# A change to a kernel

A Trainium2 kernel in raw Bass. Each change is traced through the code before it is run; then its result is given, and at the end why.

## The inputs

From the reference program:

~~~python
D_MODEL = 2048
BATCH = 1
SEQ = 256
DEPTH = 1
MIX_WIDTH = D_MODEL
GLA_HEADS = 4
GLA_DV = MIX_WIDTH // 2 // GLA_HEADS
GLA_DK = GLA_DV // 2
GLA_GATE_RANK = 16
GLA_GATE_TAU = 16.0
GLA_CHUNK = 64
DIL_HEADS = 8
DIL_DH = (MIX_WIDTH - GLA_HEADS * GLA_DV) // DIL_HEADS
DIL_PATTERNS = ((128, 1), (512, 4), (2048, 16))
DIL_BLOCK = 128
REL_BUCKETS = 32
REL_MAX_DIST = 2048
FFN_HIDDEN = -(-8 * D_MODEL // (3 * 256)) * 256
RMS_EPS = 1e-6
NEG_INF = -1e30
SPLIT_SIZES = (
    GLA_HEADS * GLA_DK,
    GLA_HEADS * GLA_DK,
    GLA_HEADS * GLA_DV,
    GLA_HEADS * GLA_DV,
    GLA_GATE_RANK,
    DIL_HEADS * DIL_DH,
    DIL_HEADS * DIL_DH,
    DIL_HEADS * DIL_DH,
)
N_IN = sum(SPLIT_SIZES)
DEPTH_2 = 2
RET_HEADS = 4
RET_HEAD_DIM = D_MODEL // 2 // RET_HEADS
RET_WIDTH = RET_HEADS * RET_HEAD_DIM
CONV_WIDTH = D_MODEL - RET_WIDTH
CONV_K = 3
RET_CHUNK = 128
EVEN_IN = 4 * RET_WIDTH + 4 * CONV_WIDTH
ATTN_HEAD_DIM = 64
ATTN_KV_HEADS = ATTN_Q_HEADS // 8
def setup_inputs(seed=0):
    out = dict(first_inputs(seed))
    for name, value in second_inputs(seed + 1).items():
        if name != "x":
            out[name + "_2"] = value
    return out
def setup_inputs(seed=0):
    import zlib
    import numpy as np
    out = dict(_drawn_inputs(seed))
    spreads = {}
    factors = {'gla_onorm_g': 5.053,
     'q_norm_g': 8.0,
     'k_norm_g': 8.0,
     'norm2_g': 3.307,
     'ev_norm_w_2': 3.147,
     'od_norm_w_2': 8.0,
     'od_q_norm_w_2': 8.0,
     'od_k_norm_w_2': 8.0,
     'od_sinks_2': 118.665}
    for name, (base, spread) in spreads.items():
        noise = np.random.default_rng([zlib.crc32(name.encode()), seed]).standard_normal(out[name].shape)
        drawn = base * np.exp(spread * noise) if base else spread * noise
        out[name] = __import__('jax').numpy.asarray(drawn.astype(out[name].dtype))
    for name, factor in factors.items():
        out[name] = (out[name] * factor).astype(out[name].dtype)
    return out
~~~

## The kernel

This version passes the check below. Parts that the changes do not touch are left out, as marked.

~~~python
from contextlib import ExitStack
import numpy as np
import concourse.bass as bass
from concourse import mybir
S, D = 256, 2048
KT = D // 128
NR, NS, LEAD = 4, 3, 2
SINGLE = 8
UW = 1024
COLS = {}
def columns():
    at = 0
    for name, n in (("ident", 128), ("n1", 16), ("n2", 16), ("nev", 16), ("nod", 16), ("on", 2), ("qg", 4),
                    ("kg", 4), ("gb", 4), ("cw", 24), ("sink", 32), ("qn2", 64), ("kn2", 64), ("tril", 128),
                    ("band", 384), ("evcos", 256), ("evsin", 256), ("odcos", 128), ("odsin", 128), ("one", 1)):
        COLS[name] = (at, at + n)
        at += n
    return at
NSMALL = columns()
XPARTS = ((0, 1), (1, 2), (2, 4), (4, 6), (6, 8), (8, 12), (12, 16))
XPIECES = ((0, 1), (1, 2)) + tuple((kt, kt + 2) for kt in range(2, KT, 2))
NORMS = ("n1", "n2", "nev", "nod")
# ... lines 23 to 75 left out
    for kind, j in (("oq", 0), ("oq", 1), ("og", 0), ("oq", 2), ("og", 1), ("oq", 3), ("og", 2), ("og", 3)):
# ... lines 77 to 100 left out
EMPTIED_BY_DVE = ("vb", "va", "add", "up", "cu")
WORK = {"cut": (1.06, 1.22, 0), "xsplit": (.9, .9, 0), "sq": (1.65, 0, 0), "norm": (0, 2.4, 0),
# ... lines 103 to 105 left out
        "gret": (1.27, 0, 0), "cc": (1.27, 0, 0), "cb": (1.27, 0, 0), "cg": (1.27, 1.2, 0), "up": (0, 1.5, 0),
        "hturn": (0, 1.78, 0), "hmix": (.63, .69, 0), "add": (0, 1.3, 0), "xturn": (.95, .96, .45),
        "mix": (.6, .69, .45), "cmix": (.63, .69, 0), "cg_mul": (0, .69, 0), "conv": (0, 1.35, 0),
        "cu": (0, 1.45, 0), "aqk": (0, 1.35, .4), "aexp": (1.3, 0, 0), "apt": (.49, 0, .33), "apv": (0, 0, .62),
        "aw": (0, .4, 0), "afin": (0, 1.45, 0), "turn": (0, .75, 0),
        "xsent": (.95, .9, 0), "msent": (.85, .8, 0), "g_gate": (0, .7, .4), "g_min": (0, .7, 0), "g_e": (1.06, 1.1, 0),
        "g_ln": (1.06, 0, 0), "g_g": (0, 1.2, 0), "g_scan": (0, 1.2, 0), "g_l": (0, 1.9, 0), "g_ek": (.63, 0, 0),
        "g_eb": (1.06, 0, 0), "g_en": (1.06, 0, 0), "g_ei": (.63, 0, 0), "g_kd": (0, .7, 0), "g_kq": (0, 3.1, 0),
        "g_kturn": (.6, 0, .45), "g_at": (0, .7, .9), "g_state": (0, .7, .9), "g_o": (1.2, 0, 1.3),
# ... lines 115 to 121 stand in the diff
class Plan:
    def __init__(self, blocks, units):
        self.order, self.said, self.there, self.norms, self.emptied = [], set(), {}, 0, set()
        self.lanes = {"first": [], "att": [], "fin": [], "post": []}
        self.pause = dict.fromkeys(self.lanes, 0)
        self.now, self.through, self.end = 0.0, {"act": 0.0, "dve": 0.0}, {}
        self.turns, self.own, self.place, self.before = [], 0, {}, {}
# ... lines 129 to 131 left out
    def say(self, *p):
        assert p not in self.said, p
        self.said.add(p)
        self.order.append(p)
        act, dve, pe = WORK.get(p[0], (0, 0, 0))
        if p[:2] == ("move", "qk"):
            act, dve = 2.06, 0
        self.now += pe
        if p[0] in ("cut", "cg", "hmix", "xturn", "mix", "cmix", "xsplit", "xsent", "msent"):
            self.work("act", act)
            self.through["dve"] = max(self.through["dve"], self.through["act"])
            self.work("dve", dve)
        else:
            self.work("act", act)
            self.work("dve", dve)
        self.end[p] = max(self.through[x] for x, n in (("act", act), ("dve", dve)) if n) if act + dve else self.now
        if p[0] in ("xturn", "mix", "hmix", "cmix", "xsent", "msent"):
            for i in range(2):
                self.there[(p[1], p[2] + i)] = p
        if p[0] == "xsplit":
            for kt in range(p[2], p[3]):
                self.there[(p[1], kt)] = p
        if p[0] == "norm":
            self.norms += 1
        if p[0] in ("oq_turn", "oapt", "oqk"):
            self.ring += [p] * (3 if p[0] == "oqk" else 1)
        if p[0] in EMPTIED_BY_ACT + EMPTIED_BY_DVE:
            self.emptied.add(p[-1])
# ... lines 160 to 167 left out
    def made(self, *p):
        for _ in range(6):
            if self.end[p] <= self.now:
                break
            yield 1
# ... lines 173 to 203 left out
        say, units = self.say, self.units
# ... lines 205 to 236 left out
        for lo, hi in XPIECES:
# ... lines 238 to 250 left out
        say, kind, a = self.say, b.done[0], b.done[1:]
# ... lines 252 to 293 left out
        elif kind in ("va", "sr", "gate", "rv", "cc", "cb"):
# ... lines 295 to 372 left out
        self.before[p] = there[-ring] if len(there) >= ring else None
# ... lines 374 to 377 left out
        while self.before[p] and self.before[p] not in self.said:
# ... lines 379 to 417 left out
    def dilated(self):
        self.say("bias_load", 0)
        self.say("bias_load", 1)
        yield 2
        yield from self.dilated_heads()
# ... lines 423 to 429 stand in the diff
    def od_quad(self, g):
        say = self.say
        yield from self.free(3)
        yield from self.room("dve", 1.0)
        say("oqk", g)
        yield 1
        yield from self.made("oqk", g)
        yield from self.room("dve", 1.0)
        say("omax", g)
        yield 1
        yield from self.made("omax", g)
        for i in range(4):
            yield from self.room("act", .6)
            say("oexp", g, i)
            yield 2
            if i % 2:
                yield from self.made("oexp", g, i)
                yield from self.free(1)
# ... lines 448 to 456 stand in the diff
    def od_gate(self, g):
        while not any(p[:2] == ("og", g // 2) for p in self.said):
            yield 1
        yield from self.room("dve", 1.0)
        self.say("ogate", g)
        yield 1
        yield from self.turned_and_sent("msent", "M5", 2 * g, "o", g)
# ... lines 464 to 487 left out
        say = self.say
# ... lines 489 to 526 left out
        say = self.say
# ... lines 528 to 540 left out
class Once:
    def __init__(self, e):
        self.e, self.seen = e, {}
    def wait_ge(self, sem, value):
        if self.seen.get(sem.num, 0) < value:
            self.e.wait_ge(sem, value)
            self.seen[sem.num] = value
class Steps:
    def __init__(self, sem):
        self.sem, self.n = sem, 0
    def mark(self, ins):
        self.n += 1
        ins.then_inc(self.sem, 1)
        return self.sem, self.n
def program(nc, t, out):
    f32, f32r, i32 = mybir.dt.float32, mybir.dt.float32r, mybir.dt.int32
# ... lines 557 to 563 left out
    place, count = {}, {}
    for p in plan.order:
        place[p] = count.get(p[0], 0)
        count[p[0]] = place[p] + 1
    def nth(*p):
# ... lines 569 to 576 stand in the diff
            turn[p], n_act = len(turn), n_act + 1
            emptied[p] = ("act", n_act)
        elif p[0] in by_dve:
            turn[p], n_dve = len(turn), n_dve + 1
            emptied[p] = ("dve", n_dve)
        elif p[0] == "oqk":
# ... lines 583 to 591 left out
        elif p[0] in EMPTIED_BY_DVE:
# ... lines 593 to 596 left out
    opened = {p: n + 1 for n, p in enumerate(opens)}
# ... lines 598 to 604 left out
        elif p[0] in ("afin", "oqk"):
# ... lines 606 to 620 left out
    with ctx:
        def sb(name, shape, dt=f32):
            return ctx.enter_context(nc.sbuf_tensor(name, shape, dt))
        def sem(name):
            return ctx.enter_context(nc.semaphore(name))
# ... lines 626 to 634 left out
        A1 = sb("A1", [128, 6144])
# ... lines 636 to 639 left out
        PB = sb("PB", [128, 4, 384])
        st = sb("st", [128, 512])
        bias = sb("bias", [128, 1024])
# ... lines 643 to 649 left out
        s_raw = [sem(f"s_raw{i}") for i in range(NR + SINGLE // 2)]
        s_xt, s_x = [sem(f"s_xt{i}") for i in range(len(XPARTS))], [sem(f"s_x{i}") for i in range(4)]
        s_first, s_warm, s_warmed = sem("s_first"), sem("s_warm"), sem("s_warmed")
        s_n1, s_small, s_rel, s_w2, s_dec = sem("s_n1"), sem("s_small"), sem("s_rel"), sem("s_w2"), sem("s_dec")
        s_bw, s_br, s_out = sem("s_bw"), [sem("s_br0"), sem("s_br1")], sem("s_out")
        s_tail, s_added = sem("s_tail"), sem("s_added")
        s_hi, s_lo, s_mul = sem("s_hi"), sem("s_lo"), sem("s_mul")
        s_bank, s_bank_act, s_bank_dve = sem("s_bank"), sem("s_bank_act"), sem("s_bank_dve")
        s_read_act, s_read_dve = sem("s_read_act"), sem("s_read_dve")
        s_pv, s_ob_act, s_ob_dve = sem("s_pv"), sem("s_ob_act"), sem("s_ob_dve")
        s_split = sem("s_split")
        s_turn, s_sent = sem("s_turn"), sem("s_sent")
        s_send, s_fetch = [sem("s_send0"), sem("s_send1")], [sem(f"s_fetch{i}") for i in range(4)]
        s_sq, s_nsum = sem("s_sq"), sem("s_nsum")
        s_root = sem("s_root")
        s_act_step, s_dve_step, s_pool_step = sem("s_act_step"), sem("s_dve_step"), sem("s_pool_step")
        s_qk_sq, s_qk_sum, s_qk_norm = sem("s_qk_sq"), sem("s_qk_sum"), sem("s_qk_norm")
        s_max, s_exp, s_gated = sem("s_max"), sem("s_exp"), sem("s_gated")
        s_g_e, s_g_ln, s_g_one, s_g_scan, s_g_l = (sem(f"s_g_{n}") for n in ("e", "ln", "one", "scan", "l"))
        s_g_ek, s_g_eb, s_g_en, s_g_ei, s_g_kd, s_g_kq = (sem(f"s_g_{n}") for n in ("ek", "eb", "en", "ei", "kd", "kq"))
        s_g_sq, s_g_sum, s_g_n = sem("s_g_sq"), sem("s_g_sum"), sem("s_g_n")
        s_rope, s_r_sq, s_r_sum, s_r_n = sem("s_rope"), sem("s_r_sq"), sem("s_r_sum"), sem("s_r_n")
        s_on_norm, s_orope = sem("s_on_norm"), sem("s_orope")
        s_conv, s_cg, s_cmix = sem("s_conv"), sem("s_cg"), sem("s_cmix")
# ... lines 674 to 680 stand in the diff
        def C(name, a=0, b=None):
            lo, hi = COLS[name]
            return small[:, lo + a:hi if b is None else lo + b]
        ident, one = C("ident"), C("one")
        def bank(*p):
            return MB[turn[p] % 3]
        def full(*p):
            return s_bank, turn[p] + 1
# ... lines 689 to 693 left out
        def moved(*p):
            by, n = emptied[p]
            return emptied_by[by], n
# ... lines 697 to 734 left out
        mx = st[:, 80:144].rearrange("p (h t) -> p h t", t=2)
# ... lines 736 to 741 left out
        nsink = st[:, 352:384]
# ... lines 743 to 776 left out
        dec_t = bias[:, :].rearrange("p (h t) -> p h t", h=4)
        cgT = PB[:, :, 0:256]
        rO = AW[:, 0:512].rearrange("p (g d) -> p g d", d=256)
        qo = A1[:, 0:2048].rearrange("p (r h t) -> p r h t", r=2, h=4)
        ko = A1[:, 2048:3072].rearrange("p (h t) -> p h t", h=4)
        vo = A1[:, 3072:3584].rearrange("p (t n) -> p t n", t=2)
        kdup = A1[:, 3584:4608].rearrange("p (t h c d) -> p t h c d", t=2, h=4, c=2)
        so = A2[:, 0:2048].rearrange("p (r t n) -> p r t n", r=2, t=2)
        tab = {"k": A2[:, 2048:2304].rearrange("p (a k e n) -> p a k e n", a=2, k=2, e=2),
# ... lines 786 to 796 stand in the diff
            groups = 4 if x == "k" else 8
            def halves(z):
                return z[:, 0:64 * groups].rearrange("p (g e n) -> p g e n", g=groups, e=2)
            tables = [tab["k" if x == "k" else "q"][:, i, k].unsqueeze(1).to_broadcast([128, groups, 2, 32])
                      for i in range(2)]
# ... lines 802 to 923 left out
        def tensor(e):
# ... lines 925 to 930 left out
            for p in plan.order:
# ... lines 932 to 937 left out
                elif kind == "mul":
# ... lines 939 to 941 left out
                    hi, lo = acts_of(b.acts)
# ... lines 943 to 1012 left out
                elif kind == "oq_turn":
                    on.wait_ge(s_orope, nth("on_rope", *a))
# ... lines 1015 to 1018 left out
                elif kind == "bias":
                    on.wait_ge(s_rel, 48)
                    on.wait_ge(*bank_free(*p))
                    e.matmul(bank(*p)[0:8, 0:384], rel, oh, start=True, stop=True).then_inc(s_bank, 1)
# ... lines 1023 to 1040 left out
                elif kind == "oqk":
                    g, j = a[0], a[0] // 2
                    on.wait_ge(*moved("oq_turn", j, 1))
                    on.wait_ge(*moved("ok_turn", 1))
                    for i in range(3):
                        on.wait_ge(*bank_free("oqk", g, i))
                    on.wait_ge(ob_by[ob_free[p][0]], ob_free[p][1])
                    for i in (0, 2):
                        heads = [(od_bank(g, n), qo[rows_of(n), j % 2, 2 * (g % 2) + n // 2, :],
# ... lines 1050 to 1052 left out
                        for n, (o, q, k) in enumerate(heads):
                            e.matmul(o[:, 128:384], q[:, 128:256], k[:, 0:256], start=True,
                                     stop=True).then_inc(s_pv if i + n == 3 else s_bank, 1)
                elif kind == "oapt":
                    g, i = a
# ... lines 1058 to 1070 stand in the diff
                        for n in (i, i + 1):
                            e.matmul(OB[rows_of(n), 128 * i:128 * i + 256], v[:, 0, :], od_turned(n)[0],
                                     start=True, stop=False, skip_group_check=True)
                        for n in (i, i + 1):
                            last = e.matmul(OB[rows_of(n), 128 * i + 128:128 * i + 256], v[:, 1, :], od_turned(n)[1],
                                            start=False, stop=True, skip_group_check=True)
                    last.then_inc(s_pv, 1)
                elif kind == "apt":
                    on.wait_ge(s_exp, nth("aexp", *a))
                    on.wait_ge(s_small, 32)
                    on.wait_ge(*bank_free(*p))
                    L, o = prob(*a), bank(*p)
# ... lines 1083 to 1085 left out
                elif kind == "apv":
                    h = a[1]
                    on.wait_ge(*moved("apt", *a))
# ... lines 1089 to 1092 left out
                    T = turned("apt", *a)
# ... lines 1094 to 1097 left out
                    e.matmul(o1, T[:, 256:384], v[:, 1, :], start=False, stop=True).then_inc(s_pv, 1)
                elif kind == "g_gate":
                    on.wait_ge(*moved(*find("gates")))
# ... lines 1101 to 1120 left out
                elif kind == "g_state":
                    on.wait_ge(*moved("g_kturn"))
# ... lines 1123 to 1129 left out
                elif kind == "g_o":
                    k, h2 = gparts[a[0]]
                    src = (Z if k == 0 else K)[:, 0:512]
                    on.wait_ge(*moved("g_at", k))
                    on.wait_ge(ob_by[ob_free[p][0]], ob_free[p][1])
                    if k == 1:
                        on.wait_ge(*moved("g_state", h2))
# ... lines 1137 to 1143 left out
                    last.then_inc(s_pv, 1)
# ... lines 1145 to 1156 left out
                elif kind == "r_pv":
                    h = a[0]
                    on.wait_ge(*moved("r_s", h))
# ... lines 1160 to 1164 left out
                    e.matmul(OB[:, 256:512], T[:, 256:384], v[:, 1, :], start=False, stop=True).then_inc(s_pv, 1)
# ... lines 1166 to 1171 left out
        def scalar(e):
            on = Once(e)
            steps = Steps(s_act_step)
# ... lines 1175 to 1179 left out
            def copy(o, i, scale=1.0):
                return e.activation(o, i, AF.Copy, scale=scale)
# ... lines 1182 to 1185 left out
            for p in plan.order:
# ... lines 1187 to 1197 left out
                elif kind in ("xturn", "mix"):
                    hi, kt = acts_of(a[0])[0], a[1]
                    gain = gain_of(p)
                    v = bank(*p)[:, :].rearrange("p (k t) -> p k t", k=2)
                    on.wait_ge(*full(*p))
# ... lines 1203 to 1210 left out
                elif kind in ("xsent", "msent"):
                    hi, kt, gain = acts_of(a[0])[0], a[1], gain_of(p)
                    on.wait_ge(*split_free(a[0]))
                    on.wait_ge(s_small, 32)
                    if a[0] == "M5":
                        on.wait_ge(s_oprod, a[3] + 1)
                        copy(hi[:, kt:kt + 2, :], od_product(a[3]).rearrange("p (c t) -> p c t", c=2)).then_inc(s_split, 1)
# ... lines 1218 to 1222 left out
                elif kind == "xsplit":
                    on.wait_ge(s_n1, 16)
                    on.wait_ge(s_xt[[lo <= a[1] < hi for lo, hi in XPARTS].index(True)], 16)
# ... lines 1226 to 1228 left out
                elif kind == "hmix":
# ... lines 1230 to 1232 left out
                    copy(mh[:, kt:kt + 2, :], hT[:, 2 * h:2 * h + 2, :]).then_inc(s_split, 1)
                elif kind == "cmix":
                    kt, h = a[1], a[3]
                    on.wait_ge(s_cg_mul, nth("cg_mul", a[2], h))
                    on.wait_ge(*split_free("M4"))
                    copy(mh[:, kt:kt + 2, :], yc[:, 2 * h:2 * h + 2, :]).then_inc(s_split, 1)
# ... lines 1239 to 1289 left out
                elif kind == "gates":
                    on.wait_ge(*product(a[-1]))
                    copy(gaT[:, :], banks(a[-1])[0][0:32, 0:256]).then_inc(s_read_act, 1)
                elif kind == "sr":
                    on.wait_ge(*product(a[-1]))
                    on.wait_ge(s_sent, sents[last_sent("msent", "M0", 14)])
# ... lines 1296 to 1302 left out
                elif kind == "aexp":
                    which, h = a
                    L = prob(which, h)
                    on.wait_ge(s_max, nth("aqk", *a))
                    for kb, (lo, hi) in enumerate(((0, 128), (128, 384))):
                        last = e.activation(L[:, lo:hi], L[:, lo:hi], AF.Exp, bias=mx[:, h, kb:kb + 1],
                                            accum_out=sm[:, h, kb:kb + 1])
                    last.then_inc(s_exp, 1)
                elif kind == "oexp":
# ... lines 1312 to 1319 stand in the diff
                    last.then_inc(s_oexp, 1)
                elif kind == "oapt":
# ... lines 1322 to 1328 stand in the diff
                               sents[last_sent("msent", "M4", 6)])
                    copy(od_product(a[0]), OB[:, :]).then_inc(s_ob_act, 1)
                elif kind == "apt":
                    on.wait_ge(*full(*p))
                    on.wait_ge(*turned_free(*p))
                    copy(turned(*p), bank(*p)[:, 0:384]).then_inc(s_bank_act, 1)
                elif kind == "g_e":
                    on.wait_ge(s_g_e, 1)
                    s_n = steps.mark(act(E, E, AF.Exp))
                elif kind == "g_ln":
                    on.wait_ge(*s_n)
                    act(E, E, AF.Ln, bias=one).then_inc(s_g_ln, 1)
                elif kind == "g_ek":
                    on.wait_ge(s_g_l, 1)
                    act(kdT, kdT, AF.Exp, scale=1.0 / 16).then_inc(s_g_ek, 1)
                elif kind == "g_eb":
                    on.wait_ge(s_g_l, 2)
                    act(E, M, AF.Exp, scale=1.0 / 16).then_inc(s_g_eb, 1)
                elif kind == "g_en":
                    act(K, M, AF.Exp, scale=-1.0 / 16).then_inc(s_g_en, 1)
                elif kind == "g_ei":
                    act(qi, by_block(Z)[:, :, 1, :], AF.Exp, scale=1.0 / 16).then_inc(s_g_ei, 1)
                elif kind == "g_kturn":
                    on.wait_ge(*full(*p))
                    on.wait_ge(s_pv, opened[("apv", "d", 7)])
                    copy(kd, bank(*p)[:, :].rearrange("p (h d) -> p h d", h=4)).then_inc(s_bank_act, 1)
                elif kind == "g_o":
                    n = a[0]
                    on.wait_ge(s_pv, opened[p])
                    on.wait_ge(*aw_free("g_o", 0))
                    copy(gT[n], OB[:, :]).then_inc(s_ob_act, 1)
                    on.wait_ge(s_ob_act, ob_n[p])
                    on.wait_ge(*moved("g_at", 1))
# ... lines 1362 to 1373 left out
                elif kind == "gret":
                    on.wait_ge(*product(a[-1]))
                    on.wait_ge(s_sent, sents[last_sent("xsent", "X2")])
                    evacuate(sgr[:, :, 512 * a[0]:512 * a[0] + 512], a[-1], AF.Silu)
                elif kind == "r_pv":
                    h = a[0]
                    on.wait_ge(s_pv, opened[p])
                    on.wait_ge(*aw_free(*p))
                    on.wait_ge(s_g_n, 4)
                    copy(AW[:, 0:512], OB[:, :]).then_inc(s_ob_act, 1)
# ... lines 1384 to 1387 left out
                elif kind in ("cc", "cb"):
# ... lines 1389 to 1392 left out
                    elif j:
                        on.wait_ge(*left("cg", 0, j - 1))
# ... lines 1395 to 1403 left out
                elif kind in ("ok_evac", "oq_evac"):
# ... lines 1405 to 1409 left out
                    else:
                        on.wait_ge(s_dup, 2)
                        if a[0]:
                            on.wait_ge(*full("oq_turn", a[0] - 1, 1))
                    evacuate(T3, b)
                elif kind == "on_sq":
# ... lines 1416 to 1419 left out
                    else:
                        width = 512
                        on.wait_ge(*taken(find("oq_evac", a[0])[-1]))
                        on.wait_ge(s_orope, nth("on_rope", a[0] - 1 if a[0] else "k", 1))
                    on.wait_ge(*flip_free(p))
                    act(w3(W1)[:, :, 0:width], T3[:, :, 0:width], AF.Square).then_inc(s_on_sq, 1)
                elif kind == "ok_turn":
                    k = a[0]
                    on.wait_ge(*full(*p))
                    copy(ko[:, :, 128 * k:128 * k + 128],
                         bank(*p)[:, :].rearrange("p (h t) -> p h t", h=4)).then_inc(s_bank_act, 1)
                elif kind == "oq_turn":
                    j, k = a
                    on.wait_ge(*full(*p))
                    on.wait_ge(s_sent, sents[last_sent("xsent", "X3")])
                    if j >= 2:
                        on.wait_ge(s_pv, opened[("oqk", 2 * (j - 2) + 1)])
                    copy(qo[:, j % 2, :, 128 * k:128 * k + 128],
                         bank(*p)[:, :].rearrange("p (h t) -> p h t", h=4)).then_inc(s_bank_act, 1)
# ... lines 1439 to 1447 left out
        def vector(e):
            on = Once(e)
            steps = Steps(s_dve_step)
            conv_done = (s_conv, 0)
            def tt(o, a, b, op):
                return e.tensor_tensor(o, a, b, op)
            def stt(o, a, s, b, op0, op1):
                return e.scalar_tensor_tensor(out=o, in0=a, scalar=s, in1=b, op0=op0, op1=op1)
            def ts1(o, i, s, op):
                return e.tensor_scalar(o, i, s, None, op)
            def reduce(o, i, op, negate=False):
                return e.tensor_reduce(o, i, AX, op, negate=negate)
# ... lines 1460 to 1474 left out
            for p in plan.order:
# ... lines 1476 to 1574 left out
                elif kind == "hturn":
                    i, b = a
                    on.wait_ge(*taken(find("up", i)[-1]))
                    if i:
                        on.wait_ge(s_split, splits[("hmix",) + hmixes[i - 1]])
# ... lines 1580 to 1597 left out
                elif kind == "norm":
# ... lines 1599 to 1601 left out
                    reduce(nsum, ss, ALU.add).then_inc(s_nsum, 1)
# ... lines 1603 to 1612 left out
                elif kind == "add":
                    b = a[0]
                    j = blocks[b].done[1]
                    if b == len(blocks) - 1:
                        on.wait_ge(s_tail, 1)
                        c = x[:, 0, 512 * j:512 * j + 512]
                        tt(c, banks(b)[0][:, :], c, ALU.add).then_inc(s_added, 1)
# ... lines 1620 to 1633 left out
                elif kind == "qk_sum":
# ... lines 1635 to 1638 left out
                    reduce(rs[:, 0:8], AW[:, :].rearrange("p (g d) -> p g d", d=128), ALU.add).then_inc(s_qk_sum, 1)
                elif kind == "qk_root":
                    root(rs[:, 0:8], rs[:, 0:8], 8, 128, (s_qk_sum, nth(*p)))
                elif kind == "qk_norm":
                    v = W0.rearrange("p (g d) -> p g d", d=128)
                    on.wait_ge(s_root, roots[("qk_root",) + a])
                    tt(v, v, rs[:, 0:8].unsqueeze(2).to_broadcast([128, 8, 128]), ALU.mult).then_inc(s_qk_norm, 1)
# ... lines 1646 to 1662 left out
                elif kind == "gates":
                    on.wait_ge(*full(*p))
                    on.wait_ge(*taken(a[-1]))
                    tt(gaT[:, :], gaT[:, :], bank(*p)[0:32, 0:256], ALU.mult).then_inc(s_bank_dve, 1)
                elif kind == "bias":
                    on.wait_ge(*full(*p))
                    tt(rows, bank(*p)[0:8, 0:384], lnn, ALU.add).then_inc(s_bank_dve, 1)
                elif kind == "aqk":
                    which, h = a
                    L, n = prob(which, h), nth(*p)
                    on.wait_ge(*full(*p))
                    if n > 4:
                        before = [q for q in plan.order if q[0] == "aqk"][n - 5]
                        on.wait_ge(*full("apt", *before[1:]))
                    on.wait_ge(s_br[h % 2], 32 * (h // 2) + 32)
                    stt(L, bank(*p)[:, 0:384], 128 ** -0.5, bias[:, 384 * (h % 2):384 * (h % 2) + 384][:, ::-1],
                        ALU.mult, ALU.add).then_inc(s_bank_dve, 1)
                    on.wait_ge(*moved(*p))
                    reduce(mx[:, h:h + 1, 0:1], L[:, 0:128].unsqueeze(1), ALU.max, True)
                    reduce(mx[:, h:h + 1, 1:2], L[:, 128:384].unsqueeze(1), ALU.max, True).then_inc(s_max, 1)
# ... lines 1683 to 1712 stand in the diff
                    on.wait_ge(s_exp, nth("aexp", which, 2 * g + 1))
                    weight = steps.mark(e.reciprocal(ri[:, hs, :], sm[:, hs, :]))
                elif kind == "ogate":
                    g, j = a[0], a[0] // 2
                    hs = slice(4 * g, 4 * g + 4)
                    on.wait_ge(s_oexp, nth("oexp", g, 3))
                    on.wait_ge(*steps.mark(tt(sm[:, hs, :], sm[:, hs, :], es[:, hs, :], ALU.add)))
                    on.wait_ge(*steps.mark(e.reciprocal(ri[:, hs, :], sm[:, hs, :])))
# ... lines 1721 to 1723 left out
                    tt(AW[:, 512:1024].rearrange("p (t h d) -> p t h d", t=2, h=4),
# ... lines 1725 to 1727 left out
                elif kind == "afin":
                    which, g = a
                    hs = slice(2 * g, 2 * g + 2)
                    on.wait_ge(s_pv, opened[("apv", which, 2 * g + 1)])
                    on.wait_ge(*weight)
                    on.wait_ge(*aw_free(*p))
                    tt(AW[:, 0:512].rearrange("p (g d) -> p g d", d=128), OB[:, :].rearrange("p (g d) -> p g d", d=128),
                       ri[:, hs, :].rearrange("p h t -> p (h t)").unsqueeze(2).to_broadcast([128, 4, 128]),
                       ALU.mult).then_inc(s_ob_dve, 1)
                elif kind == "g_gate":
                    on.wait_ge(*full(*p))
                    on.wait_ge(s_pv, opened[("apv", "d", 7)])
# ... lines 1740 to 1744 left out
                    last.then_inc(s_bank_dve, 1)
                elif kind == "g_min":
                    on.wait_ge(*moved("g_gate", 1))
                    s_n = steps.mark(ts1(M, Z, 0.0, ALU.min))
                elif kind == "g_e":
                    on.wait_ge(*s_n)
                    stt(E, M, 2.0, Z, ALU.mult, ALU.subtract).then_inc(s_g_e, 1)
# ... lines 1752 to 1754 left out
                elif kind == "g_scan":
                    on.wait_ge(s_g_one, 1)
                    on.wait_ge(*s_n)
                    e.tensor_tensor_scan(Z, K, M, 0.0, ALU.mult, ALU.add).then_inc(s_g_scan, 1)
                elif kind == "g_l":
                    Zc = Z.rearrange("p (c t) -> p c t", t=128)
                    causal = steps.mark(e.tensor_copy(C("tril").bitcast(i32), C("tril")))
                    on.wait_ge(s_g_scan, 1)
                    on.wait_ge(s_pv, opened[("apv", "d", 7)])
                    Z0 = by_block(Z)[:, :, 0, :]
                    tt(kdT, Z0[:, :, 127:128].to_broadcast([128, 4, 128]), Z0, ALU.subtract).then_inc(s_g_l, 1)
                    tt(M.rearrange("p (c t) -> p c t", t=128), Zc, Zc[:, :, 63:64].to_broadcast([128, 8, 128]),
                       ALU.subtract).then_inc(s_g_l, 1)
                elif kind == "g_kd":
# ... lines 1769 to 1771 left out
                    tt(kdT, by_block(A2[:, 1024:2048])[:, :, 0, :], kdT, ALU.mult).then_inc(s_g_kd, 1)
                elif kind == "g_kq":
# ... lines 1774 to 1782 left out
                    stt(A2[:, 0:1024], A2[:, 0:1024], 128 ** -0.5, E, ALU.mult, ALU.mult).then_inc(s_g_kq, 1)
                elif kind == "g_at":
                    on.wait_ge(*full(*p))
# ... lines 1786 to 1789 left out
                    tt(dst.bitcast(i32).rearrange("p (h t) -> p h t", h=4),
                       bank(*p)[:, :].bitcast(i32).rearrange("p (h t) -> p h t", h=4),
                       C("tril").bitcast(i32).unsqueeze(1).to_broadcast([128, 4, 128]), ALU.bitwise_and
                       ).then_inc(s_bank_dve, 1)
                elif kind == "g_state":
                    on.wait_ge(*full(*p))
                    e.tensor_copy(state[:, 512 * a[0]:512 * a[0] + 512], bank(*p)[:, :]).then_inc(s_bank_dve, 1)
                elif kind == "g_sum":
                    m = a[0]
                    on.wait_ge(s_g_sq, m + 1)
                    reduce(rg[m], (Z if m % 2 == 0 else K)[:, 512:1024].rearrange("p (g d) -> p g d", d=256),
                           ALU.add).then_inc(s_g_sum, 1)
                elif kind == "g_root":
                    root(st[:, 420:428], st[:, 420:428], 8, 256, (s_g_sum, 4))
                elif kind == "g_n":
# ... lines 1805 to 1808 left out
                    on.wait_ge(s_pv, opened[("g_o", min(m + 2, 3))])
                    on.wait_ge(*moved("g_state", h2))
# ... lines 1811 to 1815 left out
                elif kind == "on_rope":
                    on.wait_ge(s_tables, 1 if a[0] == "k" else 2)
                    k = a[1]
                    on.wait_ge(s_on_norm, nth(*p))
                    if nth(*p) > 1:
                        on.wait_ge(s_orope, nth(*p) - 1)
                    v, crossed, (cos, sin) = rope_of(a[0], k)
                    on.wait_ge(*steps.mark(tt(crossed, v[:, :, ::-1, :], sin, ALU.mult)))
                    on.wait_ge(*steps.mark(tt(v, v, cos, ALU.mult)))
                    tt(v, v, crossed, ALU.add).then_inc(s_orope, 1)
# ... lines 1826 to 1847 left out
                elif kind == "r_s":
                    h = a[0]
                    T = turned(*p)
# ... lines 1851 to 1882 left out
                elif kind == "conv":
# ... lines 1884 to 1889 left out
                    def cw(tap):
# ... lines 1891 to 1902 left out
                    for sem_n in in_place("cg", 0, j):
# ... lines 1904 to 1941 left out
        def gpsimd(e):
            on = Once(e)
            steps = Steps(s_pool_step)
            for p in plan.order:
                kind, a = p[0], p[1:]
                if kind == "bias":
                    on.wait_ge(*moved(*p))
                    e.dma_start(t["rows"], rows).then_inc(s_bw, 16)
                elif kind == "bias_load":
                    h = a[0]
                    on.wait_ge(s_bw, 16)
                    if h >= 2:
                        on.wait_ge(*moved("aqk", "d", h - 2))
# ... lines 1955 to 1958 left out
                elif kind == "g_g":
                    on.wait_ge(s_pv, opened[("apv", "d", 7)])
                    on.wait_ge(*steps.mark(e.memset(K, 1.0)))
# ... lines 1962 to 2051 left out
        blk.vector(vector)
        blk.tensor(tensor)
def constants():
    f = np.float32
    i = np.arange(128)
    c = {"ident": np.eye(128, dtype=f)}
# ... lines 2058 to 2065 stand in the diff
        return [g(a).astype(f).reshape(2, 128, d // 2).transpose(1, 0, 2).reshape(128, -1) for g in (np.cos, np.sin)]
    c["evcos"], c["evsin"] = angles(256)
    cos, sin = (z.reshape(128, 2, 1, 32) for z in angles(64))
    c["odcos"] = np.concatenate([cos, cos], 2).reshape(128, 128)
    c["odsin"] = np.concatenate([-sin, sin], 2).reshape(128, 128)
    c["one"] = np.ones((128, 1), f)
    log_g = np.log(f(1.0) - f(2.0) ** (f(-5.0) - np.arange(4, dtype=f))).astype(f).astype(np.float64)
    d0 = np.where(k >= j, k - j, 0)
    dec = np.stack([np.concatenate([np.where(k >= j, np.exp(g * d0), 0.0), np.exp(g * (128 + k - j))], 1)
                    for g in log_g], 1)
    dist = np.arange(384) - 128
    safe = np.maximum(dist, 1)
    large = 16 + (np.log(safe / 16) / np.log(2048 / 16) * 16).astype(np.int64)
# ... lines 2079 to 2084 left out
def kernel(x, norm1_g, w_in, gla_gate_w2, gla_gate_b, gla_onorm_g, q_norm_g, k_norm_g, rel_bias, w_out, norm2_g,
# ... lines 2086 to 2094 left out
    def quarters(a):
        return np.tile(np.asarray(a).reshape(4, 32).T, (4, 1))
    c, dec, oh, lnn = constants()
    c.update(n1=col(norm1_g, 16), n2=col(norm2_g, 16), nev=col(ev_norm_w_2, 16), nod=col(od_norm_w_2, 16),
             on=col(gla_onorm_g, 2), qg=quarters(q_norm_g), kg=quarters(k_norm_g), gb=col(gla_gate_b, 4),
             cw=np.asarray(ev_conv_w_2)[0].reshape(3, 8, 128).transpose(2, 1, 0).reshape(128, 24),
             sink=row(od_sinks_2), qn2=row(od_q_norm_w_2), kn2=row(od_k_norm_w_2))
# ... lines 2102 to 2122 left out
~~~

## The check

Each version is built for the chip and then run in the instruction-level simulator with its race detector on. The run must end, and the outputs must be finite and agree with the reference within bounds. A version can fail by a data race, a semaphore race, a deadlock, NaN or inf, wrong values, a read of memory that it has not written, or a refusal by the build. The simulator fills memory that was never written with NaN and refuses most reads of bytes that still belong to an earlier tile.

## Change 1, to the kernel above

~~~diff
--- before.py
+++ after.py
@@ -115,7 +115,7 @@
         "g_sum": (0, .7, 0), "g_root": (0, 2.2, 0), "g_n": (0, .9, 0), "r_s": (0, .85, .65), "r_pv": (1.2, 0, .65),
         "r_sum": (0, .7, 0), "r_root": (0, 2.2, 0), "r_n": (0, .9, 0), "eq_evac": (1.27, 0, 0),
         "eq_rope": (0, 2.2, 0), "ok_evac": (1.27, .3, 0), "oq_evac": (1.27, 0, 0), "on_sq": (1.05, 0, 0),
-        "oqk": (0, 2.2, 1.75), "omax": (0, 2.25, 0), "oexp": (1.28, 0, 0), "oapt": (.62, 0, .45), "oapv": (.6, 0, 1.6),
+        "oqk": (0, 2.9, 1.75), "omax": (0, 1.6, 0), "oexp": (1.17, 0, 0), "oapt": (.36, .84, .45), "oapv": (.6, 0, 1.6),
         "ogate": (0, 1.05, 0), "on_sum": (0, 1.2, 0), "on_root": (0, 2.2, 0), "on_norm": (0, 1.4, 0), "on_rope": (0, 2.15, 0),
         "ok_dup": (0, .8, 0), "ok_turn": (.6, 0, .45), "oq_turn": (.6, 0, .45), "og": (1.27, 0, 0)}
 SLOT = 1.36
@@ -423,7 +423,7 @@
         self.lanes["att"].append(self.gla())
     def od_heads(self, j):
         for g in (2 * j, 2 * j + 1):
-            while g >= 2 and ("oapt", g - 2, 2) not in self.said:
+            while g >= 2 and ("oapt", g - 2, 1) not in self.said:
                 yield 1
             self.spawn(self.od_quad(g))
             yield 12
@@ -448,9 +448,7 @@
                 say("oapt", g, i // 2)
         self.spawn(self.od_gate(g))
         yield 1
-        say("oapt", g, 2)
-        yield 1
-        yield from self.made("oapt", g, 2)
+        yield from self.made("oapt", g, 1)
         while g >= 2 and ("msent", "M5", 2 * g - 4, "o", g - 2) not in self.said:
             yield 1
         say("oapv", g)
@@ -569,8 +567,8 @@
         return place[p] + 1
     def find(*start):
         return next(p for p in plan.order if p[:len(start)] == start)
-    by_act = ("apt", "g_kturn", "ok_turn", "oq_turn", "oapt")
-    by_dve = ("xturn", "mix", "gates", "bias", "aqk", "g_gate", "g_at", "g_state", "r_s")
+    by_act = ("apt", "g_kturn", "ok_turn", "oq_turn")
+    by_dve = ("xturn", "mix", "gates", "bias", "aqk", "g_gate", "g_at", "g_state", "r_s", "oapt")
     turn, emptied, n_act, n_dve = {}, {}, 0, 0
     for p in plan.order:
         if p[0] in by_act:
@@ -674,7 +672,7 @@
         s_hturn, s_hmix = sem("s_hturn"), sem("s_hmix")
         s_flip, s_move, s_diag, s_cg_mul = sem("s_flip"), sem("s_move"), sem("s_diag"), sem("s_cg_mul")
         s_on_sq, s_on_sum, s_tables, s_dup = sem("s_on_sq"), sem("s_on_sum"), sem("s_tables"), sem("s_dup")
-        s_omax, s_oexp, s_oprod = sem("s_omax"), sem("s_oexp"), sem("s_oprod")
+        s_omax, s_oexp, s_oprod, s_own = sem("s_omax"), sem("s_oexp"), sem("s_oprod"), sem("s_own")
         emptied_by = {"act": s_bank_act, "dve": s_bank_dve}
         reader = {"act": s_read_act, "dve": s_read_dve}
         ob_by = {"act": s_ob_act, "dve": s_ob_dve}
@@ -786,11 +784,13 @@
                "q": A2[:, 2304:2560].rearrange("p (a k e n) -> p a k e n", a=2, k=2, e=2)}
         PO = [PT[:, :, :].rearrange("p i n -> p (i n)")[:, 0:512], bias[:, 0:512], bias[:, 512:1024]]
         def od_probs(g):
-            return A1[:, 4608:6144].rearrange("p (h n) -> p h n", h=4) if g % 2 else PB
+            return A1[:, 4608:5632].rearrange("p (h n) -> p h n", h=4) if g % 2 else PB[:, :, 0:256]
         def od_product(g):
             return TE[:, :] if g % 2 else AW[:, 0:512]
         def od_bank(g, i):
             return bank("oqk", g, i) if i < 3 else OB
+        def od_halves(z):
+            return z.rearrange("p (h c t) -> p c h t", h=2, c=2)
         def od_turned(h):
             return PO[h // 2][:, 256 * (h % 2):256 * (h % 2) + 256], PO[2][:, 128 * h:128 * h + 128]
         def rope_of(x, k):
@@ -1058,13 +1058,13 @@
                     on.wait_ge(s_oexp, nth("oexp", g, 1 if i == 0 else 3))
                     on.wait_ge(s_small, 32)
                     on.wait_ge(*bank_free(*p))
-                    tiles = [(h, c) for h in (2 * i, 2 * i + 1) for c in range(2)] if i < 2 else [(h, 2) for h in range(4)]
+                    tiles = [(h, c) for h in (2 * i, 2 * i + 1) for c in range(2)]
                     four(lambda c: bank(*p)[:, 128 * c:128 * c + 128],
                          lambda c: od_probs(g)[:, tiles[c][0], 128 * tiles[c][1]:128 * tiles[c][1] + 128]).then_inc(s_bank, 1)
                 elif kind == "oapv":
                     g = a[0]
                     on.wait_ge(s_dup, 1)
-                    on.wait_ge(*moved("oapt", g, 2))
+                    on.wait_ge(*moved("oapt", g, 1))
                     on.wait_ge(ob_by[ob_free[p][0]], ob_free[p][1])
                     v = vo[:, :, 64 * (g // 2):64 * (g // 2) + 64]
                     for i in (0, 2):
@@ -1312,8 +1312,9 @@
                     g, i = a
                     h, hs = 4 * g + i, slice(4 * g, 4 * g + 4)
                     on.wait_ge(s_omax, nth("omax", g))
-                    for kb, (lo, hi) in enumerate(((0, 128), (128, 384))):
-                        last = e.activation(od_probs(g)[:, i, lo:hi], od_probs(g)[:, i, lo:hi], AF.Exp, bias=mx[:, h, kb:kb + 1],
+                    for kb in range(2):
+                        c = od_probs(g)[:, i, 128 * kb:128 * kb + 128]
+                        last = e.activation(c, c, AF.Exp, bias=mx[:, h, kb:kb + 1], scale=64 ** -0.5,
                                             accum_out=sm[:, h, kb:kb + 1])
                     if i == 3:
                         last = act(es[:, hs, :], es[:, hs, :], AF.Exp)
@@ -1322,7 +1323,7 @@
                     g, i = a
                     on.wait_ge(*full(*p))
                     on.wait_ge(s_pv, opened[("oapv", g - 1) if g else ("r_pv", 3)])
-                    copy(PO[i], bank(*p)[:, :]).then_inc(s_bank_act, 1)
+                    copy(od_halves(PO[i])[:, 0], od_halves(bank(*p)[:, :])[:, 0]).then_inc(s_own, 1)
                 elif kind == "oapv":
                     on.wait_ge(s_pv, opened[p])
                     on.wait_ge(s_sent, sents[("msent", "M5", 2 * a[0] - 4, "o", a[0] - 2)] if a[0] > 1 else
@@ -1683,30 +1684,46 @@
                 elif kind == "oqk":
                     g = a[0]
                     if g >= 2:
-                        on.wait_ge(*full("oapt", g - 2, 2))
+                        on.wait_ge(*full("oapt", g - 2, 1))
                     elif g == 1:
                         on.wait_ge(s_pv, opened[("r_pv", 3)])
                     else:
                         on.wait_ge(s_sent, sents[last_sent("msent", "M4", 6)])
                         on.wait_ge(*full("apt", "d", 7))
-                    for i in range(4):
-                        if i < 3:
-                            on.wait_ge(*full(*p, i))
-                        else:
-                            on.wait_ge(s_pv, opened[p])
-                        stt(od_probs(g)[:, i, :], od_bank(g, i)[:, 0:384], 64 ** -0.5, C("band"), ALU.mult,
-                            ALU.add).then_inc(s_bank_dve if i < 3 else s_ob_dve, 1)
+                    own = {}
+                    for i in range(5):
+                        if i < 4:
+                            if i < 3:
+                                on.wait_ge(*full(*p, i))
+                            else:
+                                on.wait_ge(s_pv, opened[p])
+                            own[i] = steps.mark(tt(od_probs(g)[:, i, :], od_bank(g, i)[:, 0:256], C("band", 0, 256), ALU.add))
+                        if i:
+                            n = i - 1
+                            on.wait_ge(*own[n])
+                            e.copy_predicated(od_probs(g)[:, n, 128:256], C("band", 256, 384).bitcast(i32),
+                                              od_bank(g, n)[:, 256:384]).then_inc(s_bank_dve if n < 3 else s_ob_dve, 1)
                 elif kind == "omax":
                     g = a[0]
                     hs = slice(4 * g, 4 * g + 4)
                     on.wait_ge(*moved("oqk", g, 2))
                     on.wait_ge(s_ob_dve, ob_n[("oqk", g)])
-                    reduce(mx[:, hs, 0:1], od_probs(g)[:, :, 0:128], ALU.max, True)
-                    on.wait_ge(*steps.mark(reduce(mx[:, hs, 1:2], od_probs(g)[:, :, 128:384], ALU.max, True)))
-                    on.wait_ge(*steps.mark(tt(mx[:, hs, :], mx[:, hs, :],
-                                              nsink[:, hs].unsqueeze(2).to_broadcast([128, 4, 2]), ALU.min)))
+                    on.wait_ge(*steps.mark(reduce(mx[:, hs, :], od_probs(g).rearrange("p h (c n) -> p h c n", c=2),
+                                                  ALU.max, True)))
+                    on.wait_ge(*steps.mark(stt(mx[:, hs, :], mx[:, hs, :], 64 ** -0.5,
+                                               nsink[:, hs].unsqueeze(2).to_broadcast([128, 4, 2]), ALU.mult, ALU.min)))
                     tt(es[:, hs, :], mx[:, hs, :], C("sink", 4 * g, 4 * g + 4).unsqueeze(2).to_broadcast([128, 4, 2]),
                        ALU.add).then_inc(s_omax, 1)
+                elif kind == "oapt":
+                    g, i = a
+                    on.wait_ge(*full(*p))
+                    on.wait_ge(s_pv, opened[("oapv", g - 1) if g else ("r_pv", 3)])
+                    both = od_halves(bank(*p)[:, :])[:, 1]
+                    low = C("tril").unsqueeze(1).to_broadcast([128, 2, 128])
+                    stt(PO[2][:, 256 * i:256 * i + 256].rearrange("p (h t) -> p h t", h=2), both, -1.0, low, ALU.mult,
+                        ALU.mult)
+                    on.wait_ge(s_own, nth(*p))
+                    stt(od_halves(PO[i])[:, 1], low, 1.0, both, ALU.add, ALU.mult).then_inc(s_bank_dve, 1)
                 elif kind == "aw":
                     which, g = a
                     hs = slice(2 * g, 2 * g + 2)
@@ -2058,8 +2075,7 @@
     j, k = i[:, None], i[None, :]
     c["tril"] = np.where(j <= k, -1.0, 0.0).astype(f)
     cur = np.where(k <= j, 0.0, -1e30)
-    prev = np.where(k > j, 0.0, -1e30)
-    c["band"] = np.concatenate([cur, prev, cur], 1).astype(f)
+    c["band"] = np.concatenate([cur, np.zeros((128, 128)), np.where(k <= j, 1.0, 0.0)], 1).astype(f)
     def angles(d):
         inv = f(1.0) / (f(10000.0) ** (np.arange(0, d, 2, dtype=f) / f(d)))
         a = (np.arange(S, dtype=f)[:, None] * inv[None, :]).astype(f).astype(np.float64)
~~~

### Trace

1. The hunks in order.
 - WORK: new costs for `oqk`, `omax`, `oexp`, `oapt`; planning only.
 - `od_heads`, `od_quad`: there are two `oapt` per quad instead of three, and the waits name index 1.
 - `by_act`/`by_dve`: `oapt` banks now count as emptied by DVE (`s_bank_dve`).
 - A new semaphore `s_own`.
 - `od_probs`: 256 columns per head; new helper `od_halves`.
 - PE `oapt`: four tiles for each i. `oapv` waits on index 1.
 - ACT `oexp`: two 128-column exps with `scale=64 ** -0.5`.
 - ACT `oapt`: copies half the bank into half of PO[i], then `s_own`.
 - DVE `oqk`: an add and a `copy_predicated` per head. `omax`: one reduce and an `stt`. A new DVE `oapt` uses `C("tril")`.
 - `band`: now cur, zeros, and a 0/1 mask.

2. Does folding 384 scores into 256 keep the arithmetic? PE writes q1 against k0 and k1 into `o[:, 128:384]`. The old band let the k0 block through where k > j and the k1 block where k <= j. These sets are complementary. The add takes bank columns 0:256 (cur on block 0, zeros on block 1). `copy_predicated` then replaces columns 128:256 with bank columns 256:384 where the mask is 1.0, that is k <= j. The bits of 1.0 are a nonzero int32 and those of 0.0 are zero. Each query of q1 keeps exactly its 128 permitted scores. The fold is sound.

3. Do the scales agree? `omax` stores min(-max(raw)/8, nsink), and `oexp` computes exp(raw/8 + that). A masked -1e30 becomes -1.25e29 and still exponentiates to zero. The bias is identical in role to the old one, so scaling closes.

4. Are the two DVE writes in `oqk` ordered? They overlap in columns 128:256 of one head. `own[i] = steps.mark(tt(...))` and then `on.wait_ge(*own[n])` stands before the `copy_predicated`. At i=0 there is only an add; at i=1 an add for head 1, then the predicated copy for head 0; at i=4 only the copy for head 3. Heads 0 to 2 increment `s_bank_dve`, head 3 `s_ob_dve`, still one each. Each increment now sits on the second reader of the bank, and the first reader finished before it. `omax` waits `moved("oqk", g, 2)` and `s_ob_dve`. This closes.

5. Are the probability buffers large enough? Odd g uses A1 4608:5632, 4*256 = 1024 columns; even g uses PB columns 0:256 of 384. Reuse at g >= 2 waits `full("oapt", g - 2, 1)`. That turn reads heads 2 and 3, and the index 0 turn came earlier on PE, whose matmuls complete in program order by the Trainium skill's tensor page. Closed.

6. Do the two `oapt` turns drain correctly? Turn i fills 512 columns: heads 2i and 2i+1, blocks 0 and 1. ACT moves block 0 of both heads into PO[i] columns 0:128 and 256:384. DVE writes PO[2] columns 256*i to 256*i+256 and PO[i] columns 128:256 and 384:512. `od_turned(h)` reads PO[h//2] by 256 and PO[2] by 128*h, so the places match. The last DVE instruction waits `s_own >= nth`, so its `s_bank_dve` increment covers ACT's copy as well, and `oapv` waiting `moved("oapt", g, 1)` covers both engines. Writers of PO wait for `oapv` of g-1, or `r_pv` 3 at g = 0, before overwriting. Data ordering holds.

7. Can ACT and DVE read one bank together? ACT's copy and DVE's first `stt` each wait only `full(*p)`; `s_own` stands between the two DVE instructions. The Trainium skill's PSUM page says two engines on one bank and quadrant collide, reads against reads included. Whether the simulator's detector reports two reads is not printed. This is an open hazard, of schedule-dependent kind.

8. Does the split by `low` give the right values? The constant is `np.where(j <= k, -1.0, 0.0)`, row j and column k. After the transpose the partition is the key and the column the query. With low = -1 where key <= query, `both * -1 * low` keeps the k1 part, and `(low + 1) * both` keeps the k0 part. That is right if the SBUF bytes of `tril` are still the floats -1.0 and 0.0 at this time.

9. Are they? `g_l` on DVE runs `e.tensor_copy(C("tril").bitcast(i32), C("tril"))`. It casts in place: -1.0 becomes the int32 -1, bytes 0xFFFFFFFF, and 0.0 becomes 0. `g_at` uses it that way: `C("tril").bitcast(i32)` with `ALU.bitwise_and`, where an all-ones mask is needed. So after `g_l` the bytes are a bit mask and no longer a float -1.0.

10. Is `g_l` before DVE's `oapt`? `oapt` at g = 0 waits `opened[("r_pv", 3)]`, the retention of the second layer; `g_l` belongs to the gated attention of the first, whose output `r_pv` depends on. Both stand in DVE's own stream in plan order. So `low` is read after the cast on every schedule. Read as fp32, 0xFFFFFFFF has exponent all ones and nonzero mantissa, which is NaN. No printed line casts it back, the diff adds none, and the older printed uses after `g_l` need the mask form.

11. The consequence by hand, at g = 0, i = 0, key 0, query 5: low = NaN, so `both * -1 * NaN` is NaN in PO[2], and `(NaN + 1) * both` is NaN in PO[0] column 133. Where key > query the entry 0 is harmless. PE's `oapv` sums these with v, so every query column 128:256 of OB gets NaN, and M5 and the outputs follow. The vector multiply has no select that would hide it.

12. Weighing. The NaN is met on every schedule at the first quad. The shared bank read of step 7 is possible and would rank earlier only if the detector counts two reads as a conflict. Fold, scales, counts and buffer reuse hold. The forecast is NaN in the odd layer's attention, from a mask constant that has been turned into integer bits.

Verdict before the run: it produces NaN or inf (chance of passing: 6 in 100).

### Result

The version failed with a data race.

~~~text
PsumBankConflict: PSUM bank conflict (core 0): DVE READ(m0) and the earlier Activation READ(m0) both use PSUM bank 5, partitions 0-31, and nothing orders them: the earlier instruction is Activation instruction #1070 and engine DVE is only synchronized with Activation instructions through #1068.
Prior Instruction I-4277 : ACT Activation wait:S[s_bank]>=43 out=[dt.float32@PT_set:[[768, 128], [256, 2], [1, 128]]] in=[dt.float32@m0_set:[[512, 128], [256, 2], [1, 128]], 0, 1, 0] func=ActivationFunctionType.Copy  update:S[s_own]++1
Current Instruction I-7468 : DVE TensorScalarPtr wait:S[s_bank]>=43 out=[dt.float32@bias_set+512:[[1024, 128], [1, 256]]] in=[dt.float32@m0_set+128:[[512, 128], [256, 2], [1, 128]], -1, dt.float32@small_set+390:[[1671, 128], [0, 2], [1, 128]]] op0=AluOpType.mult reverse0=False op1=AluOpType.mult reverse1=False apply_transpose=False is_tensor_scalar_addr=False is_scalar_tensor_tensor=True is_tensor_tensor_scan=False negate_second_output=False 
~~~

## Trying a fix

Step 7 found this: DVE instruction I-7468, the first `stt` of `oapt`, reads bank 5 unordered against ACT's copy I-4277, because `s_own` is awaited one instruction late. The wait moves ahead of it. Steps 9 to 11's NaN in `tril`, masked behind the race, is mended with it.

~~~diff
--- before.py
+++ after.py
@@ -1719,10 +1719,12 @@
                     on.wait_ge(*full(*p))
                     on.wait_ge(s_pv, opened[("oapv", g - 1) if g else ("r_pv", 3)])
+                    on.wait_ge(s_own, nth(*p))
                     both = od_halves(bank(*p)[:, :])[:, 1]
-                    low = C("tril").unsqueeze(1).to_broadcast([128, 2, 128])
-                    stt(PO[2][:, 256 * i:256 * i + 256].rearrange("p (h t) -> p h t", h=2), both, -1.0, low, ALU.mult,
-                        ALU.mult)
-                    on.wait_ge(s_own, nth(*p))
-                    stt(od_halves(PO[i])[:, 1], low, 1.0, both, ALU.add, ALU.mult).then_inc(s_bank_dve, 1)
+                    low = C("tril").bitcast(i32).unsqueeze(1).to_broadcast([128, 2, 128])
+                    kept = PO[2][:, 256 * i:256 * i + 256]
+                    on.wait_ge(*steps.mark(tt(kept.bitcast(i32).rearrange("p (h t) -> p h t", h=2),
+                                              od_halves(bank(*p)[:, :].bitcast(i32))[:, 1], low, ALU.bitwise_and)))
+                    tt(od_halves(PO[i])[:, 1], both, kept.rearrange("p (h t) -> p h t", h=2),
+                       ALU.subtract).then_inc(s_bank_dve, 1)
                 elif kind == "aw":
                     which, g = a
~~~

ACT's copy now completes before either DVE read, and ACT never waits for DVE within the turn, so no cycle arises. The integer mask keeps the k1 part exactly, as in `g_at`; subtracting it leaves the k0 part or zero. The new read of PO[2] has its own step wait. Remaining risks are a left-out use of `tril` or PO, and another race that the first one hid. Chance of passing: 82 in 100.

The patched version passed the check.

The pass means that the race detector found no further race in this run. Awaiting `s_own` before DVE's first bank read cures the fault and gives up the overlap of that read with ACT's copy; no chip ran it. An alternative is for ACT to wait until DVE's reads are done. The `tril` hunk was not run alone: the pass shows that mask and subtraction give right values, and leaves the NaN a deduction from steps 9 to 11.

## Why change 1 failed

The deciding rule is stated by the message and by the Trainium skill's PSUM page: two engines on one bank and quadrant conflict, two reads and disjoint columns included. In the original kernel only ACT read the bank of an `oapt` turn.

A chip would be harmed when the reads overlap: the PSUM page reports an error status and wrong data for colliding reads.

The trace in hindsight. Step 7 reached the exact pair and quoted the read-against-read rule, then left it open: "Whether the simulator's detector reports two reads is not printed." Step 12 ranked it below the NaN as only possible. Yet the message shows that the detector asks for an ordering ("nothing orders them"), not for an overlap in time. Before these reads both engines wait only on PE, through `full(*p)` and `s_pv` (step 7 left out the second), so the order is missing on every schedule. Step 7's "schedule-dependent kind" is therefore false, and so is the verdict's forecast of NaN as the failure that would be met. The unordered read belongs to the very instruction that first multiplies by the mask, well before any output.

Steps 8 to 11 describe a second fault that the printed code supports. The message's `small_set+390` is `tril` (the widths before it sum to 390). That NaN was never reported by a run. The patched version does not depend on the float form: it reads `tril` as the integer mask that `g_l` left.

To carry over. When a change lets two engines access one PSUM bank in the same 32-partition quadrant, find the wait that stands before the second engine's first access to it; disjoint columns and read-only use do not excuse its absence.
